# A change to a kernel

A Trainium2 kernel in Tile. Each change is traced through the code before it is run; then its result is given, and at the end why.

## The inputs

From the reference program:

~~~python
D_MODEL = 1024
BATCH = 1
SEQ = 256
DEPTH = 2
MLA_HEADS = 4
MLA_NOPE = 128
MLA_ROPE = 64
MLA_V = 128
MLA_Q_RANK = 384
MLA_KV_RANK = 256
ROPE_THETA = 10000.0
DIFF_HEADS = 4
DIFF_QK = 64
DIFF_V = 2 * DIFF_QK
MIX_WIDTH = MLA_HEADS * MLA_V + DIFF_HEADS * DIFF_V
IN_SIZES = (MLA_Q_RANK, MLA_KV_RANK, MLA_ROPE,
            DIFF_HEADS * 2 * DIFF_QK, DIFF_HEADS * 2 * DIFF_QK, DIFF_HEADS * DIFF_V)
IN_COLS = MLA_Q_RANK + MLA_KV_RANK + MLA_ROPE + 3 * DIFF_HEADS * 2 * DIFF_QK
NUM_BUCKETS = 32
MAX_DISTANCE = 128
D_FF_DENSE = 2816
N_EXPERTS = 8
TOP_K = 2
D_FF_EXPERT = 3584
N_DENSE = (DEPTH + 1) // 2
N_MOE = DEPTH // 2
DN_ALPHA = (2 * DEPTH) ** 0.25
DN_BETA = (8 * DEPTH) ** -0.25
BLOCK_Q = 128
kernel_name = "hybrid_mla_diffattn_deepnorm_moe"
_drawn_inputs = setup_inputs
def setup_inputs(seed: int = 0) -> dict:
    key = jax.random.key(seed)
    ks = jax.random.split(key, 24)
    def nrm(k, shape, scale):
        return jax.random.normal(k, shape, jnp.float32) * scale
    col_scale = jnp.concatenate([jnp.ones((IN_COLS - DIFF_HEADS * DIFF_V,), jnp.float32),
                                 jnp.full((DIFF_HEADS * DIFF_V,), DN_BETA, jnp.float32)])
    return {
        "x": nrm(ks[0], (BATCH, SEQ, D_MODEL), 1.0),
        "rel_bias": nrm(ks[1], (NUM_BUCKETS, DIFF_HEADS), 0.5),
        "w_in": nrm(ks[2], (DEPTH, D_MODEL, IN_COLS), D_MODEL ** -0.5) * col_scale,
        "mla_q_norm": 1.0 + nrm(ks[3], (DEPTH, MLA_Q_RANK), 0.02),
        "mla_kv_norm": 1.0 + nrm(ks[4], (DEPTH, MLA_KV_RANK), 0.02),
        "mla_w_uq": nrm(ks[5], (DEPTH, MLA_Q_RANK, MLA_HEADS * (MLA_NOPE + MLA_ROPE)), MLA_Q_RANK ** -0.5),
        "mla_w_uk": nrm(ks[6], (DEPTH, MLA_KV_RANK, MLA_HEADS * MLA_NOPE), MLA_KV_RANK ** -0.5),
        "mla_w_uv": nrm(ks[7], (DEPTH, MLA_KV_RANK, MLA_HEADS * MLA_V), MLA_KV_RANK ** -0.5 * DN_BETA),
        "diff_lambda": nrm(ks[8], (DEPTH, 4, DIFF_QK), 0.1),
        "diff_norm": 1.0 + nrm(ks[9], (DEPTH, DIFF_V), 0.02),
        "w_o": nrm(ks[10], (DEPTH, MIX_WIDTH, D_MODEL), MIX_WIDTH ** -0.5 * DN_BETA),
        "ln1_g": 1.0 + nrm(ks[11], (DEPTH, D_MODEL), 0.02),
        "ln1_b": nrm(ks[12], (DEPTH, D_MODEL), 0.02),
        "ln2_g": 1.0 + nrm(ks[13], (DEPTH, D_MODEL), 0.02),
        "ln2_b": nrm(ks[14], (DEPTH, D_MODEL), 0.02),
        "ffn_w_gate": nrm(ks[15], (N_DENSE, D_MODEL, D_FF_DENSE), D_MODEL ** -0.5 * DN_BETA),
        "ffn_w_up": nrm(ks[16], (N_DENSE, D_MODEL, D_FF_DENSE), D_MODEL ** -0.5 * DN_BETA),
        "ffn_w_down": nrm(ks[17], (N_DENSE, D_FF_DENSE, D_MODEL), D_FF_DENSE ** -0.5 * DN_BETA),
        "moe_router": nrm(ks[18], (N_MOE, D_MODEL, N_EXPERTS), D_MODEL ** -0.5),
        "moe_w_gate": nrm(ks[19], (N_MOE, N_EXPERTS, D_MODEL, D_FF_EXPERT), D_MODEL ** -0.5 * DN_BETA),
        "moe_w_up": nrm(ks[20], (N_MOE, N_EXPERTS, D_MODEL, D_FF_EXPERT), D_MODEL ** -0.5 * DN_BETA),
        "moe_w_down": nrm(ks[21], (N_MOE, N_EXPERTS, D_FF_EXPERT, D_MODEL), D_FF_EXPERT ** -0.5 * DN_BETA),
    }
def setup_inputs(seed=0):
    import zlib
    import numpy as np
    out = dict(_drawn_inputs(seed))
    spreads = {}
    factors = {'mla_q_norm': 8.0, 'mla_kv_norm': 8.0, 'diff_lambda': 4.604, 'diff_norm': 8.0}
    for name, (base, spread) in spreads.items():
        noise = np.random.default_rng([zlib.crc32(name.encode()), seed]).standard_normal(out[name].shape)
        drawn = base * np.exp(spread * noise) if base else spread * noise
        out[name] = __import__('jax').numpy.asarray(drawn.astype(out[name].dtype))
    for name, factor in factors.items():
        out[name] = (out[name] * factor).astype(out[name].dtype)
    return out
~~~

## The kernel

This version passes the check below. Parts that the changes do not touch are left out, as marked.

~~~python
import math
from contextlib import ExitStack, nullcontext
import numpy as np
import concourse.bass as bass
import concourse.bacc as bacc
import concourse.tile as tile
from concourse import mybir
from concourse.bass_utils import run_bass_kernel_spmd
from concourse.masks import make_identity
F32 = mybir.dt.float32
F32R = mybir.dt.float32r
BF16 = mybir.dt.bfloat16
# ... lines 13 to 16 left out
PSUM = bass.MemoryType.PSUM
DRAM = bass.MemoryType.DRAM
P = 128
S = 256
D = 1024
KD = D // P
# ... lines 23 to 27 left out
E = 8
FE = 3584
RAW, RAW2 = 4, 2
ORDER = [3, 4, 1, 0, 5, 6, 7, 2]
NBUCKET = 32
# ... lines 33 to 39 left out
def constants():
# ... lines 41 to 45 left out
    half = NBUCKET // 2
    nf = np.maximum(n, 1).astype(f)
    large = half + (np.log(nf / f(half)) / f(math.log(MAXDIST / half)) * f(NBUCKET - half)).astype(np.int32)
    bucket = np.where(n < half, n, np.minimum(large, NBUCKET - 1))
# ... lines 50 to 57 left out
    return bass.AP(tensor=ap.tensor, offset=ap.offset, ap=[[0, n]] + [list(d) for d in ap.ap])
class Route:
    def __init__(self, nc, a, pool, n_experts):
        self.nc, self.pool, self.n = nc, pool, n_experts
        gp, dve = nc.gpsimd, nc.vector
        self.rt = pool.tile([P, KD, E], F32, name="rt")
        self.rt_dram = a['moe_router'][0].rearrange("(k p) e -> p k e", p=P)
        self.iota = pool.tile([P, S], F32, name="iota")
        gp.iota(self.iota, pattern=[[1, S]], base=0, channel_multiplier=0, allow_small_or_imprecise_dtypes=True)
        self.oh = pool.tile([P, 2, P], F32, name="oh")
# ... lines 68 to 88 stand in the diff
        n = 0
        for l, r in ((rl, xT[0]), (rh, xT[0]), (rh, xT[1])):
# ... lines 91 to 108 stand in the diff
            lj = lg[:, t].unsqueeze(1).to_broadcast([P, E, E])
            li = lg[:, t].unsqueeze(2).to_broadcast([P, E, E])
            dve.tensor_tensor(cmp[:, t], lj, li, ALU.is_gt)
            dve.tensor_tensor(eq[:, t], lj, li, ALU.is_equal)
            dve.tensor_mul(eq[:, t], eq[:, t], self.low)
            dve.tensor_add(cmp[:, t], cmp[:, t], eq[:, t])
        dve.tensor_reduce(rank.rearrange("p t e -> p (t e)"), cmp.rearrange("p t i j -> p (t i) j"),
                          axis=AX.X, op=ALU.add)
        dve.tensor_scalar(self.maskb, rank, 1.5, None, op0=ALU.is_lt)
        dve.tensor_scalar(self.maskf, rank, 1.5, None, op0=ALU.is_lt)
    def places(self, ps_pool):
        nc, pool, tri, maskb, lg = self.nc, self.pool, self.tri, self.maskb, self.lg
        dve, act, pe = nc.vector, nc.scalar, nc.tensor
        ps = ps_pool.tile([P, 512], F32, name="tr")
        pe.matmul(ps[:, 0:E], tri[:, 0], maskb[:, 0], start=True, stop=True)
        pe.matmul(ps[:, E:2 * E], tri[:, 1], maskb[:, 0], start=True, stop=False)
        pe.matmul(ps[:, E:2 * E], tri[:, 0], maskb[:, 1], start=False, stop=True)
        pe.matmul(ps[:, 2 * E:3 * E], tri[:, 1], maskb[:, 0], start=True, stop=False)
        pe.matmul(ps[:, 2 * E:3 * E], tri[:, 1], maskb[:, 1], start=False, stop=True)
        self.pos = pool.tile([P, 2, E], F32, name="pos")
# ... lines 129 to 135 stand in the diff
            act.activation(gate[:, t], lg[:, t], AF.Exp, bias=nv[:, t:t + 1])
        dve.tensor_mul(gate, gate, self.maskf)
        dve.tensor_reduce(nv[:, 2:], gate, axis=AX.X, op=ALU.add)
        dve.reciprocal(nv[:, 2:], nv[:, 2:])
        for t in range(2):
            dve.tensor_scalar(gate[:, t], gate[:, t], nv[:, 2 + t:3 + t], None, op0=ALU.mult)
    def onehot(self, e, off):
        for t in range(2):
            self.nc.vector.tensor_scalar(self.oh[:, t], self.iota[:, off:off + P], self.pos[:, t, e:e + 1],
                                         self.maskf[:, t, e:e + 1], op0=ALU.is_equal, op1=ALU.mult)
        return self.oh
    def counts(self):
        return [self.nc.values_load(self.cnti[0:1, e:e + 1], min_val=0, max_val=S) for e in range(self.n)]
def body(ctx, nc, tc, a, out, n_experts=E):
    sync, act, dve, pool, pe = nc.sync, nc.scalar, nc.vector, nc.gpsimd, nc.tensor
    const = ctx.enter_context(tc.tile_pool(name="const", bufs=1))
    raw = ctx.enter_context(tc.tile_pool(name="raw", bufs=RAW))
    dram = ctx.enter_context(tc.tile_pool(name="dram", bufs=1, space=DRAM))
    ident = const.tile([P, P], F32, name="ident")
    make_identity(nc, ident)
    neghalf = const.tile([P, 8], F32, name="neghalf")
    pool.memset(neghalf, -0.5)
    x_sb = const.tile([P, 2, D], F32, name="x_sb")
    def load(ap, src):
        sync.dma_start(ap, src)
        return ap
    def piece(src, parts=1):
        k, n = src.shape[1], src.shape[2]
        t = raw.tile([P, 4096], F32, name="piece")
        v = t[:, :k * n].rearrange("p (a b) -> p a b", b=n)
        for i in range(parts):
            ks = slice(i * k // parts, (i + 1) * k // parts)
            load(v[:, ks], src[:, ks])
# ... lines 169 to 171 left out
    ps_acc = ctx.enter_context(tc.tile_pool(name="ps_acc", bufs=4, space=PSUM))
    ps_mm = ctx.enter_context(tc.tile_pool(name="ps_mm", bufs=2, space=PSUM))
    ps_tr = ctx.enter_context(tc.tile_pool(name="ps_tr", bufs=2, space=PSUM))
    hd = const.tile([P, 2, 512], F32, name="hd")
    route = Route(nc, a, const, n_experts)
    attn = ExitStack()
    units = attn.enter_context(tc.tile_pool(name="units", bufs=1))
    pre = attn.enter_context(tc.tile_pool(name="pre", bufs=1))
    with tc.tile_pool(name="split", bufs=4, side="right") as sp, \
            tc.tile_pool(name="work", bufs=1, side="right") as wk:
# ... lines 182 to 206 left out
        def bias_tables():
            tabp = ps_tr.tile([P, 512], F32, name="tr")
# ... lines 209 to 217 left out
        def bias_flipped(shifted):
# ... lines 219 to 222 left out
            for hp in range(2):
                fl = ps_tr.tile([P, 512], F32, name="tr")
# ... lines 225 to 227 left out
            lam = wk.tile([P, DEPTH, 2], F32, name="ss")
# ... lines 229 to 239 left out
        def split_into(h, lo, src, late=False):
            hi = act.activation(h, src, AF.Copy)
            with tc.issue_after(norm[-1].ins) if late and norm else nullcontext():
                return hi, dve.tensor_sub(lo, src, h.bitcast(F32))
        def split(src):
            k, n = src.shape[1], src.shape[2]
            h = sp.tile([P, 1024], F32R, name="wh")
            lo = sp.tile([P, 1024], F32R, name="wl")
            hv = h[:, :k * n].rearrange("p (a b) -> p a b", b=n)
            lv = lo[:, :k * n].rearrange("p (a b) -> p a b", b=n)
            split_into(hv, lv, src, late=True)
            return hv, lv
        def early_split(src, hp, hn, lp, ln):
            k, n = src.shape[1], src.shape[2]
            pair = [p_.tile([P, 1024], F32, name=x).rearrange("p (a b) -> p a b", b=n).bitcast(F32R)
                    for p_, x in ((hp, hn), (lp, ln))]
            split_into(*pair, src)
            return pair
        UNITS = ["qT", "kT", "v", "L0", "L1a", "L1b", "cq", "rk"]
        def unit(name):
            return units.tile([P, 1024], F32, name=name)
        def split_units(srcs):
            out_ = []
            for i, src in enumerate(srcs):
                pair = [unit(UNITS[2 * i + j])[:, :].rearrange("p (a b) -> p a b", b=src.shape[2]).bitcast(F32R)
                        for j in range(2)]
                split_into(*pair, src)
                out_.append(tuple(pair))
            return out_
        def mm3(ps, lt, rt, start, stop):
            pe.matmul(ps, lt[1], rt[0], start=start, stop=False)
            pe.matmul(ps, lt[0], rt[0], start=False, stop=False)
            pe.matmul(ps, lt[0], rt[1], start=False, stop=stop)
        def products(parts):
            for ps, lt, rt, start, stop in parts:
                pe.matmul(ps, lt[0], rt[0], start=start, stop=False)
                pe.matmul(ps, lt[0], rt[1], start=False, stop=False)
            for ps, lt, rt, start, stop in parts:
                pe.matmul(ps, lt[1], rt[0], start=False, stop=stop)
        def at(pair, *idx):
            return tuple(p[idx] for p in pair)
        ALL = slice(None)
        TS = [slice(t * P, (t + 1) * P) for t in range(2)]
        xT = [wk.tile([P, 2, KD, P], F32R, name=n) for n in ("xTh", "xTl")]
        mT = xT
        def to_xT(t, ps_pool=ps_tr, tag="tr"):
            for q in range(2):
                tp = ps_pool.tile([P, 512], F32, name=tag)
                for j in range(4):
                    k = 4 * q + j
                    pe.transpose(tp[:, j * P:(j + 1) * P], x_sb[:, t, k * P:(k + 1) * P], ident)
                last = split_into(*at(xT, ALL, t, slice(4 * q, 4 * q + 4)), tp.rearrange("p (k n) -> p k n", k=4))
            return last
        def power(dst, src, n):
            pool.tensor_tensor(dst, src, neghalf[:, :n], ALU.pow)
        def gain_bias(g, b, l):
            gt = wk.tile([P, D], F32, name="ln_g")
            bt = wk.tile([P, D], F32, name="ln_b")
# ... lines 298 to 300 left out
        def layer_norm(t, gb, src):
            st = wk.tile([P, 2, 6], F32, name="st", bufs=2)
            for hf in range(2):
                z = x_sb[:, t, hf * 512:(hf + 1) * 512]
                dve.scalar_tensor_tensor(z, z, ALPHA, src[hf], op0=ALU.mult, op1=ALU.add)
                dve.bn_stats(st[:, hf], z)
            mv = wk.tile([P, 2], F32, name="mv", bufs=2)
            rs = wk.tile([P, 1], F32, name="rs", bufs=2)
# ... lines 309 to 311 left out
            for hf in range(2):
                hs = slice(hf * 512, (hf + 1) * 512)
                z = x_sb[:, t, hs]
                dve.scalar_tensor_tensor(z, z, mv[:, 0:1], gb[0][:, hs], op0=ALU.subtract, op1=ALU.mult)
                last = dve.scalar_tensor_tensor(z, z, rs, gb[1][:, hs], op0=ALU.mult, op1=ALU.add)
            return last
        def proj_T(pc, n, evac):
            for m in range(n):
                w = split(pc[:, :, m * P:(m + 1) * P])
                ps = ps_mm.tile([P, 512], F32, name="mm")
                for k in range(KD):
                    mm3(ps[:, :S], at(w, ALL, k), at(xT, ALL, ALL, k), k == 0, k == KD - 1)
                evac(m, ps[:, :S])
        def proj(pc, lT, kt, evac):
            ks, n = pc.shape[1], pc.shape[2]
            pss = [ps_acc.tile([P, 512], F32, name="acc") for _ in range(2)]
            for k0 in range(0, ks, 2):
                kn = min(2, ks - k0)
                w = split(pc[:, k0:k0 + kn])
                for k in range(k0, k0 + kn):
                    for t in range(2):
                        mm3(pss[t][:, :n], at(lT, ALL, t, kt + k), at(w, ALL, k - k0), k == 0, k == ks - 1)
# ... lines 334 to 339 left out
        def out_proj(pss, lT, w, wk0, k, t, first, last):
            for hf in range(2):
                mm3(pss[t][hf], at(lT, ALL, t, k), at(w, ALL, wk0, slice(hf * 512, (hf + 1) * 512)), first, last)
        def mixer(l, begin):
# ... lines 344 to 358 left out
            slabs = [pdv[:, k:k + 2] for k in range(0, KD, 2)]
            ps = [ps_mm.tile([P, 512], F32, name="mm") for _ in range(2)]
            def values(t, k):
                return ps[t], at(xT, ALL, t, k), at(wdv[k // 2], ALL, k % 2), k == 0, k == KD - 1
            if l == 0:
# ... lines 364 to 367 left out
                for k in range(KD):
                    for t in range(2):
                        mm3(*values(t, k))
            else:
                wdv = split_units(slabs)
                for t in range(2):
                    begin(t)
                    products([values(t, k) for k in range(KD)])
# ... lines 376 to 382 left out
            ss = wk.tile([P, 4], F32, name="ss")
# ... lines 384 to 386 left out
            def rotate(dst, src, t, n):
                c = rope[:, t, 0].unsqueeze(1).to_broadcast([P, n, 32])
                s = rope[:, t, 1].unsqueeze(1).to_broadcast([P, n, 32])
                tmp = pre.tile([P, 4, 2, 32], F32, name="ropet")
# ... lines 391 to 404 left out
            proj(pcq, xT, 0, square_sum(0, cq, QR))
            wuk = early_split(puk, wk, "ln_g", wk, "ln_b")
# ... lines 407 to 414 left out
            for t in range(2):
                dve.tensor_scalar(cq[:, t], raw_c[t], ss[:, t:t + 1], None, op0=ALU.mult)
                dve.tensor_scalar(ck[:, t, :KVR], raw_c[2 + t][:, :KVR], ss[:, 2 + t:3 + t], None, op0=ALU.mult)
                for j0, n, src, g in ((0, 3, cq, gq), (3, 2, ck, gkv)):
                    tp = ps_tr.tile([P, 512], F32, name="tr")
                    for j in range(n):
                        pe.transpose(tp[:, j * P:(j + 1) * P], src[:, t, j * P:(j + 1) * P], ident)
# ... lines 422 to 428 left out
                tp = ps_tr.tile([P, 512], F32, name="tr")
                pe.transpose(tp[:, :P], krr[:, t].rearrange("p a b -> p (a b)"), ident)
# ... lines 431 to 434 left out
            def transposed(src, dst, i):
                for kt in range(i + 1):
                    tp = ps_tr.tile([P, 512], F32, name="tr")
                    for h in range(HEADS):
                        pe.transpose(tp[:, h * P:(h + 1) * P], src[:, h, kt * P:(kt + 1) * P], ident)
                    act.activation(dst[kt][:, :, TS[i]], tp.rearrange("p (h n) -> p h n", h=HEADS), AF.Copy)
            def softmax(L):
                nm = wk.tile([P, 4], F32, name="nm", bufs=4)
                sm = wk.tile([P, 4], F32, name="sm", bufs=4)
# ... lines 444 to 449 left out
            for i in range(2):
# ... lines 451 to 457 left out
                for hp in range(2):
                    pss = [bank(2 * hp) for _ in range(2)]
                    for hh in range(2):
                        for c in range(2):
                            h, cs = 2 * hp + hh, slice(c * 64, (c + 1) * 64)
# ... lines 463 to 471 left out
                for h in range(HEADS):
                    hs = slice(h, h + 1)
                    dve.tensor_scalar(L[1][:, h], L[1][:, h], s1[:, hs], None, op0=ALU.mult)
                    dve.scalar_tensor_tensor(L[0][:, h], L[0][:, h], s0[:, hs], L[1][:, h],
# ... lines 476 to 480 left out
            for h in range(HEADS):
                w = split(puq[:, :, h * 192:h * 192 + P])
# ... lines 483 to 491 left out
            for t in range(2):
# ... lines 493 to 498 left out
                tp = ps_tr.tile([P, 512], F32, name="tr")
                for j in range(2):
                    pe.transpose(tp[:, j * P:(j + 1) * P],
                                 qr[:, 2 * j:2 * j + 2].rearrange("p h d -> p (h d)"), ident)
                dve.tensor_copy(qrT[:, :, TS[t]], tp[:, :S].rearrange("p (j n) -> p j n", j=2))
            for h in range(HEADS):
                hs = slice(h * P, (h + 1) * P)
                ps = bank(h)
                for k in range(2):
                    mm3(ps[:, :S], at(wuk, ALL, k, hs), at(cT, ALL, ALL, 3 + k), k == 0, k == 1)
# ... lines 509 to 515 left out
            for i in range(2):
                transposed(diff_L[i][0], aT, i)
                ps = ps_acc.tile([P, 512], F32, name="acc")
                for h in range(HEADS):
                    hs = slice(h * P, (h + 1) * P)
                    for kt in range(i + 1):
                        pe.matmul(ps[:, hs], aT[kt][:, h, TS[i]], dv[:, kt, hs], start=kt == 0, stop=kt == i)
                o = pre.tile([P, HEADS, P], F32, name="do")
                pv = ps.rearrange("p (h d) -> p h d", h=HEADS)
                sq = wk.tile([P, 4], F32, name="sq", bufs=2)
# ... lines 526 to 531 left out
                tp = ps_tr.tile([P, 512], F32, name="tr")
                for h in range(HEADS):
                    pe.transpose(tp[:, h * P:(h + 1) * P], o[:, h], ident)
# ... lines 535 to 539 left out
            for i in range(2):
# ... lines 541 to 544 left out
                for hp in range(2):
# ... lines 546 to 549 left out
                    for hh in range(2):
                        rs = slice(hh * 64, (hh + 1) * 64)
# ... lines 552 to 564 left out
            def latent_values(i):
                ps = ps_mm.tile([P, 512], F32, name="mm")
                for h in range(HEADS):
                    hs = slice(h * P, (h + 1) * P)
                    for kt in range(i + 1):
                        pe.matmul(ps[:, hs], v[:, kt, hs], aT[kt][:, h, TS[i]], start=kt == 0, stop=kt == i)
                split_into(*at(mT, ALL, i, slice(0, 4)), ps.rearrange("p (h n) -> p h n", h=HEADS))
            for k in range(4):
                w = split(pwo[1][:, k:k + 1])
# ... lines 574 to 579 left out
            w = [split(pwo[0][:, k:k + 1]) for k in range(4)]
# ... lines 581 to 587 left out
        def dense_ffn(l, begin):
# ... lines 589 to 593 left out
            for c0, cn in chunks:
                cs = slice(c0 * P, (c0 + cn) * P)
                pc = [piece(w[:, :, cs]) for w in (wg, wu)]
                pd = piece(wd[:, c0:c0 + cn])
                hT = [pre.tile([P, 2, 4, P], F32, name=f"aT{j}").bitcast(F32R) for j in range(2)]
                if c0 == 0:
                    w = split_units([p_[:, k:k + 4] for p_ in pc for k in (0, 4)])
                    pst = [[p_.tile([P, 512], F32, name=n) for _ in range(2)] for p_, n in ((ps_mm, "mm"), (ps_acc, "acc"))]
                    for t in range(2):
                        begin(t)
                        ps = pst[t]
                        products([(ps[m][:, :S], at(xT, ALL, t, k), at(w[2 * m + k // 4], ALL, k % 4),
                                   k == 0, k == KD - 1) for m in range(2) for k in range(KD)])
                    for t in range(2):
                        ps = pst[t]
                        sg = wk.tile([P, S], F32, name="sg", bufs=2)
                        act.activation(sg, ps[0][:, :S], AF.Silu)
                        dve.tensor_mul(sg, sg, ps[1][:, :S])
                        tp = ps_tr.tile([P, 512], F32, name="tr")
                        for j in range(2):
                            pe.transpose(tp[:, j * P:(j + 1) * P], sg[:, j * P:(j + 1) * P], ident)
                        split_into(*at(hT, ALL, t, slice(0, 2)), tp[:, :S].rearrange("p (j n) -> p j n", j=2))
                    pss = [[ps_acc.tile([P, 512], F32, name="acc") for _ in range(2)] for _ in range(2)]
                else:
                    for j in range(cn):
                        ps = ps_mm.tile([P, 512], F32, name="mm")
                        for m in range(2):
                            w = split(pc[m][:, :, j * P:(j + 1) * P])
                            for k in range(KD):
                                mm3(ps[:, m * S:(m + 1) * S], at(w, ALL, k), at(xT, ALL, ALL, k), k == 0, k == KD - 1)
                        sg = wk.tile([P, S], F32, name="sg", bufs=2)
                        act.activation(sg, ps[:, :S], AF.Silu)
                        dve.tensor_mul(sg, sg, ps[:, S:])
                        split_into(*at(hT, ALL, ALL, j), sg.rearrange("p (t n) -> p t n", t=2))
                if c0 + cn < nf:
                    for j in range(cn):
                        w = split(pd[:, j:j + 1])
                        for t in range(2):
                            out_proj(pss, hT, w, 0, j, t, c0 + j == 0, False)
                else:
                    w = [split(pd[:, j:j + 1]) for j in range(cn)]
                    for t in range(2):
                        for j in range(cn):
                            out_proj(pss, hT, w[j], 0, j, t, False, j == cn - 1)
# ... lines 638 to 643 left out
        route.fetch()
        begin = mixer(1, begin)
        attn.close()
        raw2 = ctx.enter_context(tc.tile_pool(name="raw2", bufs=RAW2))
        gate = ExitStack()
        units = gate.enter_context(tc.tile_pool(name="gate", bufs=1))
        w0 = []
        for n in ('moe_w_gate', 'moe_w_up'):
            w0.append(piece(rows(a[n][0, ORDER[0]])[:, :, :512], 2))
        w0[0] = split_units([w0[0][:, k:k + 2] for k in range(0, KD, 2)])
# ... lines 654 to 660 stand in the diff
        for t in range(2):
            ps = [(ps_acc if t else ps_mm).tile([P, 512], F32, name="acc" if t else "mm") for _ in range(2)]
            for m in range(2):
                products([(ps[m], at(xT, ALL, t, k), at(w0[m][k // 2], ALL, k % 2), k == 0, k == KD - 1)
                          for k in range(KD)])
            act.activation(hd[:, t], ps[0], AF.Silu)
            dve.tensor_mul(hd[:, t], hd[:, t], ps[1])
        gate.close()
        raw3 = ctx.enter_context(tc.tile_pool(name="raw3", bufs=2))
    moe(ctx, nc, tc, a, out, (raw, raw2, raw3), x_sb, hd, route, ident, neghalf, (ps_acc, ps_mm, ps_tr), n_experts)
# ... lines 671 to 677 stand in the diff
    def split_into(h, lo, src):
        act.activation(h, src, AF.Copy)
        dve.tensor_sub(lo, src, h.bitcast(F32))
    acc = mc.tile([P, 2, D], F32, name="acc")
    iota, iota4, pos, gate = route.iota, route.iota4, route.pos, route.gate
    cnt = route.counts()
    NC = FE // 512
    def picked(src, oh, j0, n=P):
        tp = ps_tr.tile([P, 512], F32, name="tr")
        for j in range(4):
            for t in range(2):
                pe.matmul(tp[:, j * n:(j + 1) * n], src[:, t, (j0 + j) * P:(j0 + j + 1) * P], oh[:, t, :n],
                          start=t == 0, stop=t == 1)
        return tp
# ... lines 692 to 698 stand in the diff
                              op0=ALU.is_equal, op1=ALU.mult)
            pe.transpose(tp[:, t * P:(t + 1) * P], so[:, t], ident)
        act.activation(sc, tp[:, :S], AF.Copy)
    xg = [mc.tile([P, KD, P], F32R, name=n) for n in ("xgh", "xgl")]
    xg2 = mc.tile([P, KD, P], F32, name="xg2")
    h2 = mc.tile([P, 512], F32, name="h2")
    hT2 = mc.tile([P, 512], F32, name="hT2")
    def prepare(e, sc):
        oh = route.oh if e == ORDER[0] else route.onehot(e, 0)
        for q in range(2):
            ks = slice(4 * q, 4 * q + 4)
            split_into(xg[0][:, ks], xg[1][:, ks], slots(picked(x_sb, oh, 4 * q)))
        if e == ORDER[0]:
            act.activation(hT2, picked(hd, oh, 0), AF.Copy)
# ... lines 713 to 718 stand in the diff
        hv = h.rearrange("p (a b) -> p a b", b=n)
        lv = lo.rearrange("p (a b) -> p a b", b=n)
        split_into(hv, lv, src)
        return hv, lv
    def mm3(ps, lt, rt, start, stop):
        pe.matmul(ps, lt[1], rt[0], start=start, stop=False)
        pe.matmul(ps, lt[0], rt[0], start=False, stop=False)
        pe.matmul(ps, lt[0], rt[1], start=False, stop=stop)
    HS = [slice(0, 512), slice(512, D)]
    class Many:
        spare = (ps_acc, "acc")
        def __init__(self, e, first):
            self.y = [ps_acc.tile([P, 512], F32, name="acc") for m in range(2)]
            if first:
                self.hT = self.parts(hT2)
        def parts(self, tp):
            hT = [wk.tile([P, 512], F32R, name=n, bufs=1) for n in ("hTh", "hTl")]
            split_into(hT[0], hT[1], tp)
# ... lines 737 to 757 stand in the diff
            pass
        def turned(self):
            tp = ps_tr.tile([P, 512], F32, name="tr")
            for j in range(4):
                pe.transpose(tp[:, j * P:(j + 1) * P], self.h[:, j * P:(j + 1) * P], ident)
# ... lines 763 to 769 stand in the diff
                if j % 2:
                    free(j // 2)
        def end(self, total):
            act.activation(hd[:, 0], self.y[0], AF.Copy)
            dve.tensor_copy(hd[:, 1], self.y[1])
    class Few:
        spare = (ps_acc, "acc")
        def __init__(self, e, first):
            self.xg = xg2[:, :, :64]
            dve.tensor_add(self.xg, *(x[:, :, :64].bitcast(F32) for x in xg))
            self.y = ps_acc.tile([P, 512], F32, name="acc")
            self.hT = slots(hT2)[:, :, :64]
        def pair(self, ps, lt, rts, start, stop):
            for g in range(2):
# ... lines 784 to 802 stand in the diff
            tp = ps_tr.tile([P, 512], F32, name="tr")
            for j in range(4):
                pe.transpose(tp[:, j * 64:(j + 1) * 64], self.h[:64, j * P:(j + 1) * P], ident[:64, :64])
            act.activation(self.hT, slots(tp, 64), AF.Copy)
# ... lines 807 to 813 stand in the diff
        def end(self, total):
            pool.memset(hd[64:], 0.0)
            act.activation(hd[:64, 0], self.y[:64], AF.Copy)
            dve.tensor_copy(hd[:64, 1], self.y[64:])
    class More(Many):
        n = P
        spare = (ps_tr, "tr")
        def __init__(self, e, first):
            Many.__init__(self, e, first)
            self.e, self.first = e, first
            self.y2 = [ps_acc.tile([P, 512], F32, name="acc") for m in range(2)]
            self.todo = True
        def pick2(self):
            self.todo = False
            oh = route.onehot(self.e, P)
            if self.first:
                act.activation(hT2[:, :4 * self.n], picked(hd, oh, 0, self.n)[:, :4 * self.n], AF.Copy)
            for q in range(2):
                act.activation(xg2[:, 4 * q:4 * q + 4, :self.n], slots(picked(x_sb, oh, 4 * q, self.n), self.n),
# ... lines 833 to 839 stand in the diff
            else:
                dve.tensor_mul(h2, h2, self.ps)
        def more(self, c, m, w, k0):
            if k0 == 0:
                if self.todo:
                    self.pick2()
                elif m == 0:
                    self.turned2()
                self.ps = ps_tr.tile([P, 512], F32, name="tr")
            self.products2(w, k0)
            if k0 + 4 == KD:
                self.act2(m)
        def turned2(self):
            tp = ps_tr.tile([P, 512], F32, name="tr")
            for j in range(4):
                pe.transpose(tp[:, j * P:(j + 1) * P], h2[:, j * P:(j + 1) * P], ident)
            act.activation(hT2, tp, AF.Copy)
        def last2(self):
            self.turned2()
            self.back = xg2.rearrange("p k n -> p (k n)").rearrange("p (h n) -> p h n", h=2)
            self.sc2 = route.oh.rearrange("p t n -> p (t n)")
            weights_back(self.e, self.places, self.sc2)
# ... lines 862 to 868 stand in the diff
            self.down2(c, w)
            if c == NC - 1:
                act.activation(self.back[:, 0], self.y2[0], AF.Copy)
                dve.tensor_copy(self.back[:, 1], self.y2[1])
            Many.down(self, c, w, free)
        def end(self, total):
            scatter(self.sc2, self.back, total)
            Many.end(self, total)
    class Some(More):
        n = 32
        places = iota4.rearrange("p a b -> p (a b)")
        def products2(self, w, k0):
# ... lines 881 to 887 stand in the diff
            dve.tensor_add(b, b, self.ps[:64, :256])
            if m == 0:
                act.activation(a, b, AF.Silu)
            else:
                dve.tensor_mul(a, a, b)
        def turned2(self):
            tp = ps_tr.tile([P, 512], F32, name="tr")
            for b in range(2):
                pe.transpose(tp[:, b * 64:(b + 1) * 64], h2[:64, b * P:(b + 1) * P], ident[:64, :64])
            act.activation(hT2[:, :P].rearrange("p (a b n) -> p a b n", a=2, b=2),
                           tp[:, :P].rearrange("p (b a n) -> p a b n", a=2, b=2), AF.Copy)
# ... lines 899 to 905 stand in the diff
            for hf in range(2):
                ps = total[t][hf] if total else ps_tr.tile([P, 512], F32, name="tr")
                pe.matmul(ps, sc[:, t * P:(t + 1) * P], y[:, hf], start=not total, stop=last or not total)
                if not total:
                    o = acc[:, t, HS[hf]]
                    dve.tensor_add(o, o, ps)
# ... lines 912 to 935 stand in the diff
                if c > c0:
                    wy.turned()
                if c == 0:
                    scatter(before)
            wy.up(c, [view(place[u]) for u in us], between, lambda m, half: done(us[m], half))
            if c:
                wy.down(c - 1, view(place[i, c, 2]), lambda half: done((i, c, 2), half))
        if after is not None:
            prepare(ORDER[i + 1], after)
        wy.turned()
        wy.last2()
        total = None
        if after is None:
            total = [[p_.tile([P, 512], F32, name=n) for hf in range(2)] for p_, n in ((ps_mm, "mm"), wy.spare)]
# ... lines 950 to 956 stand in the diff
        wy.down(NC - 1, view(place[i, NC, 2]), lambda half: done((i, NC, 2), half))
        wy.end(total)
        if after is None:
            scatter(mine, hd, total, True)
            last_norm(total, gb)
    def last_norm(z, gb):
        o = out.rearrange("o (t p) d -> p (o t) d", p=P)
        sums = wk.tile([P, 8], F32, name="sums", bufs=1)
        for t in range(2):
            mv = wk.tile([P, 2], F32, name="mv")
            rs = wk.tile([P, 1], F32, name="rs")
            if t == 0:
                st = wk.tile([P, 2, 6], F32, name="st")
                for hf in range(2):
                    dve.bn_stats(st[:, hf], z[t][hf])
                dve.bn_aggr(mv, st)
                dve.tensor_scalar(mv[:, 1:2], mv[:, 1:2], 1e-5, None, op0=ALU.add)
            else:
                for hf in range(2):
                    act.activation(hd[:, hf], z[t][hf], AF.Copy, scale=-1.0 / (32 * D), accum_out=sums[:, hf:hf + 1])
                act.activation(sums[:, 2:3], sums[:, 0:1], AF.Identity, bias=sums[:, 1:2])
                act.activation(mv[:, 0:1], sums[:, 2:3], AF.Copy, scale=-32.0)
                for hf in range(2):
                    act.activation(hd[:, hf], z[t][hf], AF.Square, scale=1.0 / 32, bias=sums[:, 2:3],
                                   accum_out=sums[:, 4 + hf:5 + hf])
                pool.tensor_tensor(mv[:, 1:2], sums[:, 4:5], sums[:, 5:6], ALU.add)
                pool.tensor_scalar(mv[:, 1:2], mv[:, 1:2], 1e-5, None, op0=ALU.add)
            pool.tensor_tensor(rs, mv[:, 1:2], neghalf[:, :1], ALU.pow)
            for hf in range(2):
                v = acc[:, t, HS[hf]]
# ... lines 987 to 1003 stand in the diff
                    expert(i, More, before, after, mine)
                with c160.Else():
                    expert(i, Some, before, after, mine)
            with c128.Else():
                expert(i, Many, before, after, mine)
        with c64.Else():
            expert(i, Few, before, after, mine)
        before, mine = mine, after
def kernel(**inputs):
# ... lines 1013 to 1018 left out
    out = nc.dram_tensor("out_0_dram", (1, S, D), F32, kind="ExternalOutput").ap()
    with tile.TileContext(nc) as tc, ExitStack() as ctx:
        body(ctx, nc, tc, aps, out)
    r = run_bass_kernel_spmd(nc, [arrays], core_ids=[0])
    return r.results[0]["out_0_dram"]
~~~

## The check

Each version is built for the chip and then run in the instruction-level simulator with its race detector on. The run must end, and the outputs must be finite and agree with the reference within bounds. A version can fail by a data race, a semaphore race, a deadlock, NaN or inf, wrong values, a read of memory that it has not written, or a refusal by the build. The simulator fills memory that was never written with NaN and refuses most reads of bytes that still belong to an earlier tile. Tile gives a tile its slot at its first write; tiles of one tag take their slots in the order in which the code first writes them, while other ready work may be reordered; a deadlock over slots is found when the kernel is built.

## Change 1, to the kernel above

~~~diff
--- before.py
+++ after.py
@@ -68,21 +68,21 @@
         self.iota4 = pool.tile([P, 4, 32], F32, name="iota4")
         gp.iota(self.iota4, pattern=[[0, 4], [1, 32]], base=P, channel_multiplier=0,
                 allow_small_or_imprecise_dtypes=True)
-        self.tri = pool.tile([P, 2, P], BF16, name="tri")
+    def fetch(self):
+        self.nc.gpsimd.dma_start(self.rt, self.rt_dram)
+    def logits(self, ps_pool, xT, ident, tmp):
+        nc, gp, self.tmp = self.nc, self.nc.gpsimd, tmp
+        dve, act, pe = nc.vector, nc.scalar, nc.tensor
+        self.tri = tmp.tile([P, 2, P], BF16, name="tri")
         gp.memset(self.tri, 1.0)
         gp.affine_select(out=self.tri[:, 0], in_=self.tri[:, 0], compare_op=ALU.is_gt, fill=0.0, base=0,
                          pattern=[[1, P]], channel_multiplier=-1)
-        self.low = pool.tile([P, E, E], F32, name="low")
+        self.low = tmp.tile([P, E, E], F32, name="low")
         gp.memset(self.low, 1.0)
         gp.affine_select(out=self.low, in_=self.low, compare_op=ALU.is_gt, fill=0.0, base=0,
                          pattern=[[1, E], [-1, E]], channel_multiplier=0)
-    def fetch(self):
-        self.nc.gpsimd.dma_start(self.rt, self.rt_dram)
-    def logits(self, ps_pool, xT, ident):
-        nc, pool = self.nc, self.pool
-        dve, act, pe = nc.vector, nc.scalar, nc.tensor
-        rh = pool.tile([P, KD, E], F32R, name="rth")
-        rl = pool.tile([P, KD, E], F32R, name="rtl")
+        rh = tmp.tile([P, KD, E], F32R, name="rth")
+        rl = tmp.tile([P, KD, E], F32R, name="rtl")
         act.activation(rh, self.rt, AF.Copy)
         dve.tensor_sub(rl, self.rt, rh.bitcast(F32))
         ps = ps_pool.tile([P, 512], F32, name="tr")
@@ -91,18 +91,18 @@
             for k in range(KD):
                 pe.matmul(ps[:E, :S], l[:, k], r[:, :, k], start=n == 0, stop=n == 3 * KD - 1)
                 n += 1
-        lt = pool.tile([E, S], F32, name="lt")
+        lt = tmp.tile([E, S], F32, name="lt")
         dve.tensor_copy(lt, ps[:E, :S])
         tp = ps_pool.tile([P, 512], F32, name="tr")
         for t in range(2):
             pe.transpose(tp[:, t * E:(t + 1) * E], lt[:, t * P:(t + 1) * P], ident[:E, :E])
-        self.lg = pool.tile([P, 2, E], F32, name="lg")
+        self.lg = tmp.tile([P, 2, E], F32, name="lg")
         dve.tensor_copy(self.lg.rearrange("p t e -> p (t e)"), tp[:, :2 * E])
     def choose(self):
         pool, dve, lg = self.pool, self.nc.vector, self.lg
-        cmp = pool.tile([P, 2, E, E], F32, name="cmp")
-        eq = pool.tile([P, 2, E, E], F32, name="eq")
-        rank = pool.tile([P, 2, E], F32, name="rank")
+        cmp = self.tmp.tile([P, 2, E, E], F32, name="cmp")
+        eq = self.tmp.tile([P, 2, E, E], F32, name="eq")
+        rank = self.tmp.tile([P, 2, E], F32, name="rank")
         self.maskf = pool.tile([P, 2, E], F32, name="maskf")
         self.maskb = pool.tile([P, 2, E], BF16, name="maskb")
         for t in range(2):
@@ -129,7 +129,7 @@
         dve.tensor_copy(self.pos.rearrange("p t e -> p (t e)"), ps[:, :2 * E])
         self.cnti = pool.tile([P, E], I32, name="cnti")
         dve.tensor_copy(self.cnti, ps[:, 2 * E:3 * E])
-        nv = pool.tile([P, 4], F32, name="nv")
+        nv = self.tmp.tile([P, 4], F32, name="nv")
         self.gate = gate = pool.tile([P, 2, E], F32, name="gate")
         dve.tensor_reduce(nv[:, :2], lg, axis=AX.X, op=ALU.max, negate=True)
         for t in range(2):
@@ -654,7 +654,7 @@
         begin(0)
         w0[1] = [split(w0[1][:, k:k + 2]) for k in range(0, KD, 2)]
         begin(1)
-        route.logits(ps_tr, xT, ident)
+        route.logits(ps_tr, xT, ident, units)
         route.choose()
         route.places(ps_tr)
         route.onehot(ORDER[0], 0)
@@ -671,7 +671,6 @@
 def moe(ctx, nc, tc, a, out, raws, x_sb, hd, route, ident, neghalf, psums, n_experts):
     sync, act, dve, pool, pe = nc.sync, nc.scalar, nc.vector, nc.gpsimd, nc.tensor
     ps_acc, ps_mm, ps_tr = psums
-    mk = ctx.enter_context(tc.tile_pool(name="mpick", bufs=2))
     sp = ctx.enter_context(tc.tile_pool(name="msplit", bufs=3))
     mc = ctx.enter_context(tc.tile_pool(name="mconst", bufs=1))
     wk = ctx.enter_context(tc.tile_pool(name="mwork", bufs=2))
@@ -692,7 +691,7 @@
     def slots(tp, n=P):
         return tp[:, :4 * n].rearrange("p (k n) -> p k n", k=4)
     def weights_back(e, places, sc):
-        so = mk.tile([P, 2, P], F32, name="so", bufs=1)
+        so = route.oh
         tp = ps_tr.tile([P, 512], F32, name="tr")
         for t in range(2):
             dve.tensor_scalar(so[:, t], places, pos[:, t, e:e + 1], gate[:, t, e:e + 1],
@@ -713,6 +712,7 @@
         weights_back(e, iota[:, :P], sc)
     raw, raw2, raw3 = raws
     pieces = [pool_.tile([P, 4096], F32, name="piece") for pool_ in (raw, raw, raw2, raw2, raw, raw, raw3, raw3)]
+    halves = [p_[:, n * 2048:(n + 1) * 2048] for p_ in pieces for n in range(2)] + [mc.tile([P, 2048], F32, name="half")]
     def split(src, n):
         h = sp.tile([P, 1024], F32R, name="wh")
         lo = sp.tile([P, 1024], F32R, name="wl")
@@ -737,21 +737,19 @@
             return hT
         def up(self, c, w, between, free):
             ps = [ps_mm.tile([P, 512], F32, name="mm") for m in range(2)]
-            sg = wk.tile([P, 512], F32, name="sg", bufs=1)
-            h = wk.tile([P, 512], F32, name="h", bufs=1)
             for m in range(2):
                 for k0 in range(0, KD, 2):
-                    s = split(w[m][:, k0:k0 + 2], 512)
+                    s = split(w[m][k0 // 4][:, k0 % 4:k0 % 4 + 2], 512)
                     for k in range(k0, k0 + 2):
                         mm3(ps[m], [x[:, k] for x in xg], [x[:, k - k0] for x in s], k == 0, k == KD - 1)
                     if k0 % 4 == 2:
-                        self.more(c, m, w[m], k0 - 2)
+                        self.more(c, m, w[m][k0 // 4], k0 - 2)
                         free(m, k0 // 4)
                 if m == 0:
-                    act.activation(sg, ps[0], AF.Silu)
                     between()
-            dve.tensor_mul(h, sg, ps[1])
-            self.h = h
+                    self.h = wk.tile([P, 512], F32, name="h", bufs=1)
+                    act.activation(self.h, ps[0], AF.Silu)
+            dve.tensor_mul(self.h, self.h, ps[1])
         def more(self, c, m, w, k0):
             pass
         def last2(self):
@@ -763,7 +761,7 @@
             self.hT = self.parts(tp)
         def down(self, c, w, free):
             for j in range(4):
-                s = split(w[:, j:j + 1], D)
+                s = split(w[j // 2][:, j % 2:j % 2 + 1], D)
                 for hf in range(2):
                     mm3(self.y[hf], [x[:, j * P:(j + 1) * P] for x in self.hT], [x[:, 0, HS[hf]] for x in s],
                         c == 0 and j == 0, c == NC - 1 and j == 3)
@@ -784,19 +782,17 @@
                 self.last = pe.matmul(ps[64 * g:64 * g + 64], lt, rts[g], start=start, stop=stop)
         def up(self, c, w, between, free):
             ps = ps_mm.tile([P, 512], F32, name="mm")
-            sg = wk.tile([P, 512], F32, name="sg", bufs=1)
-            h = wk.tile([P, 512], F32, name="h", bufs=1)
             for k in range(KD):
-                self.pair(ps, self.xg[:, k], [w[m][:, k] for m in range(2)], k == 0, k == KD - 1)
+                self.pair(ps, self.xg[:, k], [w[m][k // 4][:, k % 4] for m in range(2)], k == 0, k == KD - 1)
                 if k == 3:
                     between()
                 if k == 3:
                     free(0, 0)
             for u in ((0, 1), (1, 0), (1, 1)):
                 free(*u)
-            act.activation(sg[:64], ps[:64], AF.Silu)
-            dve.tensor_mul(h[:64], sg[:64], ps[64:])
-            self.h = h
+            self.h = wk.tile([P, 512], F32, name="h", bufs=1)
+            act.activation(self.h[:64], ps[:64], AF.Silu)
+            dve.tensor_mul(self.h[:64], self.h[:64], ps[64:])
         def last2(self):
             pass
         def turned(self):
@@ -807,7 +803,7 @@
         def down(self, c, w, free):
             with tc.issue_after(self.last.ins):
                 for j in range(4):
-                    self.pair(self.y, self.hT[:, j], [w[:, j, hs] for hs in HS],
+                    self.pair(self.y, self.hT[:, j], [w[j // 2][:, j % 2, hs] for hs in HS],
                               c == 0 and j == 0, c == NC - 1 and j == 3)
                     if j % 2:
                         free(j // 2)
@@ -833,7 +829,7 @@
                                AF.Copy)
         def products2(self, w, k0):
             for k in range(k0, k0 + 4):
-                pe.matmul(self.ps, xg2[:, k], w[:, k], start=k == 0, stop=k == KD - 1)
+                pe.matmul(self.ps, xg2[:, k], w[:, k - k0], start=k == 0, stop=k == KD - 1)
         def act2(self, m):
             if m == 0:
                 act.activation(h2, self.ps, AF.Silu)
@@ -862,7 +858,7 @@
         def down2(self, c, w):
             for hf in range(2):
                 for j in range(4):
-                    pe.matmul(self.y2[hf], hT2[:, j * P:(j + 1) * P], w[:, j, HS[hf]],
+                    pe.matmul(self.y2[hf], hT2[:, j * P:(j + 1) * P], w[j // 2][:, j % 2, HS[hf]],
                               start=c == 0 and j == 0, stop=c == NC - 1 and j == 3)
         places = iota[:, P:]
         def down(self, c, w, free):
@@ -881,7 +877,7 @@
             for k in range(k0, k0 + 4, 2):
                 for g in range(4):
                     pe.matmul(self.ps[32 * g:32 * g + 32, :256], xg2[:, k + g // 2, :32],
-                              w[:, k + g // 2, g % 2 * 256:g % 2 * 256 + 256], start=k == 0, stop=k == KD - 2)
+                              w[:, k - k0 + g // 2, g % 2 * 256:g % 2 * 256 + 256], start=k == 0, stop=k == KD - 2)
         def act2(self, m):
             a, b = h2[:64, :256], h2[:64, 256:]
             act.activation(b, self.ps[64:, :256], AF.Copy)
@@ -899,7 +895,7 @@
         def down2(self, c, w):
             for hf in range(2):
                 for j in range(4):
-                    pe.matmul(self.y2[hf][32 * j:32 * j + 32], hT2[:, 32 * j:32 * j + 32], w[:, j, HS[hf]],
+                    pe.matmul(self.y2[hf][32 * j:32 * j + 32], hT2[:, 32 * j:32 * j + 32], w[j // 2][:, j % 2, HS[hf]],
                               start=c == 0, stop=c == NC - 1)
     def scatter(sc, y=hd, total=None, last=False):
         for t in range(2):
@@ -912,24 +908,26 @@
     flow = [(i, c, m) for i in range(n_experts) for c in range(0 if i else 1, NC + 1) for m in range(3)
             if (m < 2 and c < NC) or (m == 2 and c)]
     place = {u: g for g, u in enumerate(flow)}
-    def fetch(g, half):
+    def fetch(q):
+        g, half = q // 2, q % 2
         if g >= len(flow):
             return
         i, c, m = flow[g]
         w = a[('moe_w_gate', 'moe_w_up', 'moe_w_down')[m]][0, ORDER[i]].rearrange("(k p) n -> p k n", p=P)
         src = w[:, :, c * 512:(c + 1) * 512] if m < 2 else w[:, 4 * c - 4:4 * c]
         k, parts = src.shape[1] // 2, 2 if g + 1 == len(flow) else 1
-        v = view(g)
+        v = view(g)[half]
         for p in range(parts):
-            ks = slice(half * k + p * k // parts, half * k + (p + 1) * k // parts)
-            sync.dma_start(v[:, ks], src[:, ks])
+            ks = slice(p * k // parts, (p + 1) * k // parts)
+            sync.dma_start(v[:, ks], src[:, half * k + ks.start:half * k + ks.stop])
     def view(g):
-        return pieces[g % len(pieces)].rearrange("p (a b) -> p a b", b=512 if flow[g][2] < 2 else D)
+        return [halves[q % len(halves)].rearrange("p (a b) -> p a b", b=512 if flow[g][2] < 2 else D)
+                for q in (2 * g, 2 * g + 1)]
     def expert(i, way, before, after, mine):
         c0 = 0 if i else 1
         wy = way(ORDER[i], i == 0)
         def done(u, half):
-            fetch(place[u] + len(pieces), half)
+            fetch(2 * place[u] + half + len(halves))
         for c in range(c0, NC):
             us = [(i, c, 0), (i, c, 1)]
             def between():
@@ -950,7 +948,7 @@
             for t in range(2):
                 for hf in range(2):
                     pe.matmul(total[t][hf], ident, acc[:, t, HS[hf]], start=True, stop=False)
-            free = pieces[place[i, NC - 1, 0] % len(pieces)]
+            free = halves[2 * place[i, NC - 1, 0] % len(halves)]
             gb = [free[:, m * D:(m + 1) * D] for m in range(2)]
             for v, n in zip(gb, ('ln2_g', 'ln2_b')):
                 sync.dma_start(v, bcast(a[n][1]))
@@ -987,17 +985,15 @@
                 dve.scalar_tensor_tensor(v, z[t][hf], mv[:, 0:1], gb[0][:, HS[hf]], op0=ALU.subtract, op1=ALU.mult)
                 dve.scalar_tensor_tensor(v, v, rs, gb[1][:, HS[hf]], op0=ALU.mult, op1=ALU.add)
                 sync.dma_start(o[:, t, HS[hf]], v)
-    def room():
-        return mk.tile([P, S], F32, name="sc", bufs=3)
-    mine, before = room(), None
+    backs = [mc.tile([P, S], F32, name=f"sc{n}") for n in range(2)]
+    mine, before = backs[0], None
     prepare(ORDER[0], mine)
     for t in range(2):
         act.activation(acc[:, t], x_sb[:, t], AF.Copy, scale=ALPHA)
-    for g in range(len(pieces)):
-        for half in range(2):
-            fetch(g, half)
+    for q in range(len(halves)):
+        fetch(q)
     for i, e in enumerate(ORDER):
-        after = room() if i + 1 < n_experts else None
+        after = backs[(i + 1) % 2] if i + 1 < n_experts else None
         with tc.If(cnt[e] > 64) as c64:
             with tc.If(cnt[e] > P) as c128:
                 with tc.If(cnt[e] > P + 32) as c160:
~~~

### Trace

1. The hunks in diff order.
- `Route.__init__`/`logits`: `tri`, `low`, `rth`, `rtl`, `lt`, `lg` move from the const pool to `tmp`; `gp` builds `tri` and `low` inside `logits`.
- `choose`: `cmp`, `eq`, `rank` go to `self.tmp`; `places`: `nv` goes to `self.tmp`.
- Call site: `route.logits(ps_tr, xT, ident, units)`.
- `moe`: pool `mk` is removed; `so = route.oh`.
- `halves`: 16 half views of `pieces` plus tile `half` of [P, 2048].
- `Many.up`, `Few.up`: no `sg`; `h` is created after `between()` and multiplied in place.
- `down`, `products2`, `down2`: indices into halves.
- `fetch(q)`, `view`, `done`: modulus 17 over halves.
- `gb` in `halves[...]`; `sc` becomes two fixed tiles `backs`.

2. Which pool is `units` at the call, and does it outlive every reader? `units = gate.enter_context(...)` precedes it, so `tmp` is the gate pool. `logits`, `choose` and `places(ps_tr)` all run before `gate.close()`. Afterwards `moe` takes `route.iota, route.iota4, route.pos, route.gate`, and `onehot` takes `iota`, `pos`, `maskf`, `oh`; `counts` takes `cnti`. All remain in `self.pool`. The names in gate are qT, kT, v, L0, L1a, L1b, cq, rk, and none equals tri, low, rth, rtl, lt, lg, cmp, eq, rank or nv, so no tag is shared.

3. Are `tri` and `low` written before they are read? The memset of the whole `tri` and the affine_select on `tri[:, 0]` stand at the top of `logits`; `places` reads both planes later. `low` is written before `choose`. GpSimd touches SBUF only. `logits` no longer names `pool`; its printed lines use `nc`, `gp`, `tmp`, `dve`, `act`, `pe`. Tile orders these accesses.

4. Does `so = route.oh` destroy a live one-hot? In `prepare`, `picked(x_sb, oh, ...)` for q=0 and 1, then `picked(hd, oh, 0)` for the first expert, stand before `weights_back(e, iota[:, :P], sc)`. The overwrite follows the last matmul read. `More.pick2` makes its own with `route.onehot(self.e, P)`, so it needs nothing kept.

5. `More.last2` sets `self.sc2 = route.oh...` and calls `weights_back(self.e, self.places, self.sc2)`, so source and destination are now one tile. Order: DVE writes so[:, 0], PE transposes it into tp[:, 0:128]; DVE writes so[:, 1], PE transposes into tp[:, 128:256]; only then does `act.activation(sc, tp[:, :S], AF.Copy)` overwrite all 256 columns. That copy depends on both transposes, so both reads are over. Does anything touch `oh` before `scatter(self.sc2, self.back, total)`? The next `prepare` precedes `last2`; between `last2` and `end` are only the `total` matmuls, the `gb` loads and `down`. The alias is harmless.

6. Two `backs` where there were three slots. i=0: mine=0, before=None, after=1. i=1: mine=1, before=0, after=0. `after` and `before` are one tile. `scatter(before)` is traced in `between` at c == 0; `prepare(ORDER[i + 1], after)` comes after the c loop. For i≥1, c0=0, so the scatter always happens first. i=7: mine=backs[1], before=backs[0], after=None, and `scatter(mine, hd, total, True)` reads backs[1], untouched since i=6 prepared it. The overwrite is a tracked write after read.

7. Ring of 17. NC=7; expert 0 has 19 units, the others 21, hence 166 units and 332 halves. Start: q=0..16 fill slots 0..16. The first unit g=0 reads slots 0 and 1; `done` on half 0 fetches q=17 to slot 0. g=8 is q=16 (tile `half`) and q=17 (slot 0). Middle: g=100 uses q=200, 201, slots 13, 14; freeing them fetches 217 and 218, slots 13, 14. Last: g=165 is q=330, 331, slots 7, 8; 347 gives g=173 and returns.

8. Does every `free` follow all reads of its half? `Many.up`: at k0=2, half 0 has been read with columns 0..3, then `self.more(c, m, w[m][0], 0)`, then `free(m, 0)`; at k0=6, half 1 likewise with base 4. `products2` reads k - k0 = 0..3. `Some` reads k - k0 + g//2, with k - k0 in {0, 2}, so 0..3. `Many.down` frees half j//2 at j=1 and j=3 after reading rows 0 and 1; `More.down` runs `down2` over both halves first. `Few.up` frees (0,0) at k=3 after the matmul with k=3, the others after the loop. All four ways free each half once, in the same order, so the branches agree on what the ring holds.

9. Is a half fetched before its read in trace order? The largest read-ahead within a unit pair is 4 halves, against a distance of 17 from the free that triggers the fetch. It is.

10. Shapes. For m<2, a half is [P, 4, 512] and k=4; for m=2 it is [P, 2, 1024] and k=2. Source rows are `half * k + ks.start`, so 0..3 and 4..7, or 0..1 and 2..3. The last unit has parts=2: ks=0:1, 1:2. These cover each half fully.

11. `gb`: place[7,6,0]=162, q=324, 324 % 17 = 1. The half holds 2048 columns, exactly two rows of D. Would 341 be fetched there? g=170 ≥ 166, no. Remaining unit 165 uses slots 7 and 8. The load follows the last `up` in the code, so it waits for its reads.

12. The new `h`. In `Many.up`, `between()` calls `wy.turned()`, which reads the old `self.h`; only afterwards is `self.h` rebound and written by Silu. With bufs=1 the slot waits for those transposes, which need only `ps_tr` and the old h, not the new tile. `ps[0]` is held meanwhile, but nothing in `between` wants a `mm` slot. `dve.tensor_mul(self.h, self.h, ps[1])` is elementwise in place with one PSUM input, legal by the Trainium skill's PSUM page. In `Few`, in0 is SBUF at partition 0 and in1 PSUM at 64, only one SBUF input. No cycle shows.

13. Space in `moe`, in bytes per partition. Removed: const 512+256+256+256+1024+64+512+512+64+32 = 3488; mk 4096; sg 2048; sum 9632. Added: half 8192, sc 2048; sum 10240. Net +608. Full sum: raw pools 131072; msplit 24576; mc 8192+8192+4096+2048+2048+8192+2048 = 34816; wk 2048+4096 and about 288 small = 6432; const 512+32+8192+4096+256+1024+1024+512+64+32+64+32+64 = 15904. Total 212800. The Trainium skill's SBUF page gives 224−16 KiB, 212992, which it calls approximate. It fits with next to nothing left on the printed tiles. A const tile in the left-out lines could break this; none is printed.

14. The gate phase: const loses 3488 and gate gains 3488, so that peak is unchanged; the attention phase gets smaller.

15. Weighing: indexing, ring order, the `oh` alias and the two `backs` all close. The riskiest new access is the write of `sc2` over its own source, closed by `act.activation(sc, tp[:, :S], AF.Copy)` depending on both transposes. The remaining doubt is step 13's narrow margin: were a refusal to come, it would be for space. The forecast is a pass.

Verdict before the run: it passes the check (chance of passing: 87 in 100).

### Result

The version passed the check.

## Why change 1 passed

A near version deadlocked:

~~~text
DeadlockException: Deadlock detected!
Tile sc_8429 (needed by I-8430, BassTileConditionalBlock from kernel.py::999) is waiting for a slot of tag 'sc' (without tag= or offset=, a tile's tag is its name) of pool 'mpick' (bufs=2); all of that tag's slots are held by sc_4682, sc_4740.
If the tiles on a line above must be live at the same time, raise bufs= for their tag or give some of them another tag.
  line 1018, in kernel: with tile.TileContext(nc) as tc, ExitStack() as ctx:
~~~

From that version to this one:

~~~diff
--- before.py
+++ after.py
@@ -672,5 +672,4 @@
     sync, act, dve, pool, pe = nc.sync, nc.scalar, nc.vector, nc.gpsimd, nc.tensor
     ps_acc, ps_mm, ps_tr = psums
-    mk = ctx.enter_context(tc.tile_pool(name="mpick", bufs=2))
     sp = ctx.enter_context(tc.tile_pool(name="msplit", bufs=3))
     mc = ctx.enter_context(tc.tile_pool(name="mconst", bufs=1))
@@ -987,7 +986,6 @@
                 dve.scalar_tensor_tensor(v, v, rs, gb[1][:, HS[hf]], op0=ALU.mult, op1=ALU.add)
                 sync.dma_start(o[:, t, HS[hf]], v)
-    def room():
-        return mk.tile([P, S], F32, name="sc")
-    mine, before = room(), None
+    backs = [mc.tile([P, S], F32, name=f"sc{n}") for n in range(2)]
+    mine, before = backs[0], None
     prepare(ORDER[0], mine)
     for t in range(2):
@@ -996,5 +994,5 @@
         fetch(q)
     for i, e in enumerate(ORDER):
-        after = room() if i + 1 < n_experts else None
+        after = backs[(i + 1) % 2] if i + 1 < n_experts else None
         with tc.If(cnt[e] > 64) as c64:
             with tc.If(cnt[e] > P) as c128:
~~~

The easiest place to break was the third live `sc`. In `expert(i, ...)`, `scatter(before)` reads expert i-1's tile and `prepare(ORDER[i + 1], after)` writes a third, both inside one `tc.If` block, which Tile schedules as a unit, while `scatter` of the next pass still needs `mine`.

With `room()` returning a fresh tile from `mpick` (bufs=2), the tile of `after` at i=1 needs a slot before the block can be placed. Both slots belong to the first two tiles, and the last reader of the older one, `scatter(before)`, is inside that same block. The message says so: `sc_8429`, needed by the `BassTileConditionalBlock`, waits for slots held by `sc_4682` and `sc_4740`. That these are the tiles of `before` and `mine` is likely.

`backs = [mc.tile([P, S], F32, name=f"sc{n}") for n in range(2)]` with `after = backs[(i + 1) % 2]` asks for no new slot. `after` is the very tile `before` names, so its rewrite is an ordinary write after read, and `if c == 0: scatter(before)` stands before `prepare(...)`. Two tiles therefore suffice. The kernel before change 1 was protected by `bufs=3` in `room()`.

The rule comes from the message and Tile's slot handling, not from the chip.

The trace in hindsight. The forecast was right. Step 6 decided it: at i=1 `after` and `before` are both `backs[0]`, the read comes first, and i=7 reads `backs[1]`. It argued order only and did not say that a fresh tile inside the conditional block would need a slot, the near version's fault.

Recounted: 19+7·21=166 units, 332 halves; 200%17=13, 324%17=1, 330%17=7.

Step 13 rested on no const tile standing in left-out lines. The pass settles that space sufficed and that step 12 holds in the simulator on the paths that ran; the exact margin is not shown by any run.

To carry over. When tiles that rotate across conditional blocks lose a slot, count those live inside one block, including the one whose last reader is in it. Reusing one named tile avoids the slot wait, but its values are right only if the old read precedes the new write in the code.
